# A change to a kernel

A Trainium2 kernel in raw Bass. Each change is traced through the code before it is run; then its result is given, and at the end why.

## The inputs

From the reference program:

~~~python
D_MODEL = 1024
BATCH = 1
SEQ = 256
DEPTH = 1
GRID_W = 64
CTX_LEN = 256
MLA_HEADS = 8
MLA_Q_RANK = 256
MLA_KV_RANK = 256
MLA_NOPE = 64
MLA_ROPE = 32
MLA_V = 64
MLA_SCALE = (MLA_NOPE + MLA_ROPE) ** -0.5
Q_BLOCK = 128
RET_HEADS = 4
RET_DK = 128
RET_DV = 128
RET_CHUNK = 128
D_FF = 2816
CONV_WIDTH = 3
ROPE_BASE = 10000.0
EPS = 1e-6
MLA_WIDTH = MLA_HEADS * MLA_V
RET_WIDTH = RET_HEADS * RET_DV
MIX_WIDTH = MLA_WIDTH + RET_WIDTH
IN_SIZES = (MLA_Q_RANK, MLA_KV_RANK, MLA_ROPE, RET_HEADS * RET_DK, RET_HEADS * RET_DK, RET_WIDTH, RET_WIDTH)
IN_SPLITS = tuple(int(v) for v in np.cumsum(IN_SIZES)[:-1])
IN_COLS = int(sum(IN_SIZES))
CHUNK = 64
D_MIX = D_MODEL
SWA_HEAD_DIM = 64
SWA_HEADS = (D_MIX // 2) // SWA_HEAD_DIM
SWA_KV_HEADS = 2
SWA_WIDTH = SWA_HEADS * SWA_HEAD_DIM
SWA_KV_WIDTH = SWA_KV_HEADS * SWA_HEAD_DIM
WINDOW = 128
WINDOW_CHUNKS = WINDOW // CHUNK
HGRN_HEAD_DIM = 128
HGRN_WIDTH = D_MIX - SWA_WIDTH
D_IN = sum(IN_SIZES_2)
MEM_LEN = 256
def setup_inputs(seed=0):
    out = dict(first_inputs(seed))
    for name, value in second_inputs(seed + 1).items():
        if name != "x":
            out[name + "_2"] = value
    return out
def setup_inputs(seed=0):
    import zlib
    import numpy as np
    out = dict(_drawn_inputs(seed))
    spreads = {}
    factors = {'g_norm1': 7.161,
     'g_q': 8.0,
     'g_kv': 8.0,
     'g_ret': 8.0,
     'g_norm2': 6.408,
     'conv_b': 6.005,
     'sinks_2': 64.0,
     'hgrn_lb_2': 5.966}
    for name, (base, spread) in spreads.items():
        noise = np.random.default_rng([zlib.crc32(name.encode()), seed]).standard_normal(out[name].shape)
        drawn = base * np.exp(spread * noise) if base else spread * noise
        out[name] = __import__('jax').numpy.asarray(drawn.astype(out[name].dtype))
    for name, factor in factors.items():
        out[name] = (out[name] * factor).astype(out[name].dtype)
    return out
~~~

## The kernel

This version passes the check below. Parts that the changes do not touch are left out, as marked.

~~~python
import math
from contextlib import ExitStack
import concourse.bass as bass
import numpy as np
from concourse import mybir
F32 = mybir.dt.float32
F32R = mybir.dt.float32r
U32 = mybir.dt.uint32
ALU = mybir.AluOpType
ACT = mybir.ActivationFunctionType
AX_X = mybir.AxisListType.X
P = 128
# ... lines 13 to 15 left out
TOK = T * P
# ... lines 17 to 84 left out
        seen = (k_chunk[None, :] <= q_chunk[:, None]) & (k_chunk[None, :] >= q_chunk[:, None] - 2)
        at = C_SWA + t * P
# ... lines 87 to 107 left out
SUMS_BESIDE = {**{(name, n): 1 for name in ("rv", "rg") for n in range(4)}, ("ukv1", 0): 14,
               ("wout1", 0): 1, ("wout1", 1): 1,
               **{(f"down{p}", n): 1 for p, n in ((0, 0), (0, 2), (0, 4), (0, 6), (0, 8), (0, 10), (1, 4), (1, 6))}}
# ... lines 111 to 113 left out
def plan_panels(a):
# ... lines 115 to 138 left out
    for p in range(2):
        add(f"down{p}", "rows", a["w_down"], 512 * p, 512, kt=KF)
# ... lines 141 to 162 left out
NORMS = [("x1", D, 1), ("ctx", D, 1), ("cq", 256, 1), ("ckv", 256, 1), ("ckvc", 256, 1), ("mem", D, 1),
         ("x2", D, 2), ("final", D, 4), ("mixpost", D, 2), ("xpre", D, 1), ("xpost", D, 2), ("ffnpre", D, 1),
# ... lines 165 to 171 left out
POWS = ["x1", "ctx", "cq", "ckv", "ckvc", "mem", "ret", "x2", "final", "hgrn",
# ... lines 173 to 176 left out
POW_COLS = {**{f"{name}{t}": 1 for name in ("mixpost", "xpost", "ffnpost") for t in range(T)}, "ret": 8, "hgrn": 8, "final": 4}
# ... lines 178 to 210 left out
def build(nc, a, const, out):
# ... lines 212 to 241 left out
    with ExitStack() as ctx:
        base = (nc.sbuf_base + 63) // 64 * 64
        at = [base]
# ... lines 245 to 262 left out
        fbuf = sb("fbuf", [P, 2, 2, TOK])
# ... lines 264 to 289 left out
        at[0] = prob_at
        rstate = sb("rstate", [P, 2, 512])
        rtmp = sb("rtmp", [P, 2, 512])
        at[0] = epoch
# ... lines 294 to 296 left out
        at[0] = c_parts_at
# ... lines 298 to 314 left out
        at[0] = shared
# ... lines 316 to 321 left out
        at[0] = after_hc
# ... lines 323 to 327 left out
        after_rows = at[0]
        at[0] = after_hc
        q_row = sb("q_row", [P, T, MLA_H, DQ])
        k_row = sb("k_row", [P, 2 * T, MLA_H // 2, DQ])
        V = sb("V", [P, 2 * T, MLA_H, 64])
        assert at[0] <= after_rows
        at[0] = after_rows
        rv_row = sb("rv_row", [P, T, 512])
        sgate = sb("sgate", [P, T, 512])
        decay_at = at[0]
        decay = sb("decay", [P, RH, T, TOK])
        after_ret = at[0]
        at[0] = decay_at
        kT1 = sb("kT1", [P, MLA_H // 2, 2 * TOK])
        assert at[0] <= after_ret
        at[0] = after_ret
        xi_b = sb("xi_b", [P, RH, TOK])
        xi = (xi_f, xi_b)
        bn = sb("bn", [P, T, RH, 6])
        mv = sb("mv", [P, T, RH, 2])
        at[0] = h_at
        rqT = sb("rqT", [P, RH, TOK])
        rkT = sb("rkT", [P, RH, TOK])
        qT = sb("qT", [P, MLA_H, TOK])
        at[0] = h_at
        kT0 = sb("kT0", [P, MLA_H // 2, 2 * TOK])
        kT = (kT0, kT1)
        at[0] = epoch + 4 * (C_END - C_E1 + 3 * D)
        act_hi = sb("act_hi", [P, KF, TOK], F32R)
        act_lo = sb("act_lo", [P, KF, TOK], F32R)
        conv = sb("conv", [P, 2, 2, 2, TOK])
        sg = sb("sg", [P, 2, 2, TOK])
        prod = sb("prod", [P, 2, 2, TOK])
        g_final = sb("g_final", [P, D])
        ffn_end = at[0]
        at[0] = epoch
        k3 = sb("k3", [P, C_END - C_E1])
        g_post = sb("g_post", [P, 3, D])
        hsq = sb("hsq", [P, T, HH])
        sinks = sb("sinks", [P, SWA_H])
        onorm = sb("onorm", [P, P])
        aqT = sb("aqT", [P, 4, TOK])
# ... lines 370 to 375 stand in the diff
        logf = sb("logf", [P, HH, TOK])
        cum = sb("cum", [P, HH, TOK])
        bmid = sb("bmid", [P, HH, TOK])
        e_b = sb("e_b", [P, HH, TOK])
        qd = sb("qd", [P, HH, TOK])
        kz_row = sb("kz_row", [P, T, 512])
        hi_row = sb("hi_row", [P, T, 512])
        hg = sb("hg", [P, T, 512])
        AT = sb("AT", [P, T, 512])
        state = sb("state", [P, 3, 512])
        end = at[0]
        at[0] = qs_at
        sxqT = sb("sxqT", [P, KD, TOK])
        at[0] = qs_at
        mix_row = sb("mix_row", [P, T, D])
        at[0] = end
        Vx = sb("Vx", [P, T, D])
        assert at[0] >= ffn_end
        KxT = sb("KxT", [P, KD, TOK])
        assert top[0] <= nc.sbuf_usable_end, (top[0], nc.sbuf_usable_end)
        bank = [ctx.enter_context(nc.psum_tensor(f"bank{i}", [P, 512], F32)) for i in range(8)]
        def sem(name):
            return ctx.enter_context(nc.semaphore(name))
        raw_landed = [sem(f"raw_landed{i}") for i in range(NRAW)]
        w_hi_ready = sem("w_hi_ready")
        unit_ready = sem("unit_ready")
        w_used = sem("w_used")
        filled = [sem(f"filled{i}") for i in range(8)]
        freed = [sem(f"freed{i}") for i in range(8)]
        act_step = sem("act_step")
        dve_step = sem("dve_step")
        in_c = sem("in_c")
        in_vec = sem("in_vec")
        in_conv = sem("in_conv")
        in_ident = sem("in_ident")
        in_sel = sem("in_sel")
        in_k1 = sem("in_k1")
        in_decay = sem("in_decay")
        in_mem = sem("in_mem")
        in_ctxx = sem("in_ctxx")
        in_x = [sem(f"in_x{t}") for t in range(T)]
        in_gate = sem("in_gate")
        gate_zero = sem("gate_zero")
        in_gains = sem("in_gains")
        in_k3 = sem("in_k3")
        in_post = sem("in_post")
        mhalf_ready = sem("mhalf_ready")
        rs12_ready = sem("rs12_ready")
        csilu_ready = sem("csilu_ready")
        acol_ready = sem("acol_ready")
        c_hi_ready = sem("c_hi_ready")
        c_lo_ready = sem("c_lo_ready")
        row_ready_act = sem("row_ready_act")
        xg_ready = sem("xg_ready")
        lb_in_ready = sem("lb_in_ready")
        lb_exp_ready = sem("lb_exp_ready")
        ssq_ready = sem("ssq_ready")
        var_ready = sem("var_ready")
        rstd_ready = sem("rstd_ready")
        row_ready = sem("row_ready")
        turn_hi = sem("turn_hi")
        turn_lo = sem("turn_lo")
        ret_row_ready = sem("ret_row_ready")
        wctx_ready = sem("wctx_ready")
        decay_ready = sem("decay_ready")
        decay_exp_ready = sem("decay_exp_ready")
        xi_ready = sem("xi_ready")
        qx_ready = sem("qx_ready")
        ret_out_ready = sem("ret_out_ready")
        q_row_ready = sem("q_row_ready")
        kpe_ready = sem("kpe_ready")
        nmax_ready = sem("nmax_ready")
        exp_ready = sem("exp_ready")
        pv_done = sem("pv_done")
        res_ready = sem("res_ready")
        conv_ready = sem("conv_ready")
        sg_ready = sem("sg_ready")
        xscale_ready = sem("xscale_ready")
        prod_ready = sem("prod_ready")
        act_hi_ready = sem("act_hi_ready")
        act_lo_ready = sem("act_lo_ready")
        f_ready = sem("f_ready")
        log_ready = sem("log_ready")
        cum_ready = sem("cum_ready")
        hexp_ready = sem("hexp_ready")
# ... lines 461 to 466 stand in the diff
        def ready(eng, name):
            b, n = place[name]
            eng.wait_ge(filled[b], n + 1)
        def emptied(eng, name):
            b, n = place[name]
            eng.wait_ge(freed[b], n + 1)
        def ps(name):
            return bank[place[name][0]]
        def free(ins, name):
            ins.then_inc(freed[place[name][0]], 1)
        def vec(name, k=None):
            g, c, n = VEC[name]
            return vcol[g][:, c:c + n] if k is None else vcol[g][:, c + k:c + k + 1]
        def multiplied(eng, i):
            group, _, last = group_of(ROUNDS[i])
            if last:
                ready(eng, ("o",) + group)
            else:
                eng.wait_ge(pv_done, sum(not group_of(r)[2] for r in ROUNDS[:i + 1]))
        vec_src = {}
        for vs in VEC_GROUPS:
            for name, n in vs:
                if name.startswith("conv_w"):
                    v = a["conv_w"][int(name[-1]), :]
                elif name == "hgrn_lb_2":
                    v = a[name].rearrange("l n -> (l n)")
                else:
                    v = a[name]
                vec_src[name] = v.rearrange("(r p) -> r p", p=P)
        def unit_view(t, u):
            _, _, nk, cols, _ = units[u]
            return t[:, 0:nk * cols]
        def sum_of(p):
            n = SUMMED.index(p) % 4
            return (modrow if n < 2 else late_sum)[:, n % 2, :]
        def gate_of(p):
            return gate[:, p // 8, 512 * (p % 2):512 * (p % 2) + 512]
        def released(eng, u):
            if u in ends:
                ready(eng, ("end", units[u][0]))
            else:
                eng.wait_ge(w_used, inner[u])
# ... lines 509 to 558 left out
        RES = {"wout": 4, "down": 8, "final": 10, "mixpost": 14, "xpost": 18, "ffnpost": 22}
# ... lines 560 to 570 left out
        def _(pe):
# ... lines 572 to 598 left out
            def panel(name, outs, step, before=None):
# ... lines 600 to 603 left out
                for u in units_of[name]:
# ... lines 605 to 624 left out
                    final = u == last_unit[name]
                    begin = u == first_unit[name]
                    for use in outs:
                        for kk in range(nk):
# ... lines 629 to 631 left out
                            ins = step(k, use, hi[:, kk, :], lo[:, kk, :], begin and kk == 0, final and kk == nk - 1)
                        if final:
                            fill(ins, use)
                    if not final:
# ... lines 636 to 640 left out
            def rows_steps(name, xh, xl, before=None, ctxT=None, b=None):
# ... lines 642 to 654 left out
                def step(k, use, hi, lo, first, last):
                    t = use[1]
                    sh, sl = (xh, xl) if t < T else ctxT
                    s = slice((t % T) * P, (t % T + 1) * P)
# ... lines 659 to 680 left out
            def turn(name, wait_src=None, pairs=None, banks=None):
# ... lines 682 to 689 left out
                if name in UNSCALED:
# ... lines 691 to 693 left out
                    for t in range(T):
                        if t:
                            keep_busy(ps(("turn", name, ps_[0]))[:, P:2 * P], BUSY.get(name, 0))
                        for p in ps_:
                            pe.wait_ge(res_ready, RES[BEFORE[name]] - 2 * T + 2 * t + p // 2 + 1)
# ... lines 699 to 870 left out
            def retention(ret_banks):
                for t in range(T):
# ... lines 873 to 876 left out
                    for d in range(2):
                        emptied(pe, ("rstate", d))
                        emptied(pe, ("rv", d))
                    pe.wait_ge(qx_ready, 2)
                    s = slice(t * P, (t + 1) * P)
                    for h in range(RH):
                        c = slice(h * P, (h + 1) * P)
                        pe.matmul(o[:, c], decay[:, h, 0, s], rv_row[:, 0, c], start=True, stop=False)
                        pe.matmul(o[:, c], decay[:, h, 1, s], rv_row[:, 1, c], start=False, stop=False)
                        pe.matmul(o[:, c], xi[0][:, h, s], rstate[:, 0, c], start=False, stop=False)
                        ins = pe.matmul(o[:, c], xi[1][:, h, s], rstate[:, 1, c], start=False, stop=True)
                    fill(ins, use)
            keys(0)
            four = [next_small() for _ in range(4)]
            for t in range(T):
                for g in range(2):
                    use = ("qT", t, g)
                    o = claim(use, four[2 * t + g])
                    pe.wait_ge(q_row_ready, t + 1)
                    for h in range(4):
                        ins = pe.transpose(o[0:DQ, h * P:(h + 1) * P], q_row[:, t, 4 * g + h, :], ident)
                    fill(ins, use)
            retention(four[0:2])
            turn_keys(0, four[2:4] * 2)
            keys(1)
            turn_keys(1, four[2:4] + four[0:2])
            def attend(kind, work=()):
                rounds = [r for r in ROUNDS if r[0] == kind]
                start = ROUND[rounds[0]]
                def score(r):
                    i = ROUND[r]
                    _, t, h = r
                    use = ("score",) + r
                    o = claim(use, SCORE_BANKS[kind][i % len(SCORE_BANKS[kind])])
                    s = slice(t * P, (t + 1) * P)
                    if kind == "mla":
                        if i == start:
                            keep_busy(o[:, 0:P], BUSY["score"])
                            for t_ in range(T):
                                for p in range(2):
                                    emptied(pe, ("qT", t_, p))
                            for p in range(2):
                                for t_ in range(2 * T):
# ... lines 920 to 927 stand in the diff
                        pe.matmul(o[:, 0:TOK], sxqT[:, 2 * h, s], KxT[:, 2 * h, :], start=True, stop=False)
                        ins = pe.matmul(o[:, 0:TOK], sxqT[:, 2 * h + 1, s], KxT[:, 2 * h + 1, :],
                                        start=False, stop=True)
                    fill(ins, use)
                def turn_probs(r):
                    i = ROUND[r]
                    use = ("probT",) + r
                    o = claim(use, TURN_BANKS[kind][i % len(TURN_BANKS[kind])])
                    if kind == "swa":
                        pe.wait_ge(exp_ready, i - start + 1)
                    else:
                        emptied(pe, ("score",) + r)
                    for j in range(key_tiles(kind, r[1])):
                        ins = pe.transpose(o[:, j * P:(j + 1) * P], prob_of(i)[:, j * P:(j + 1) * P], ident)
                    fill(ins, use)
                def times_values(r):
                    i = ROUND[r]
                    _, t, h = r
                    group, at_, last = group_of(r)
                    if at_ == 0:
                        claim(("o",) + group, 7)
                    o = ps(("o",) + group)
                    w = XD if kind == "x" else 64
                    emptied(pe, ("probT",) + r)
                    nk = key_tiles(kind, t)
                    for j in range(nk):
                        v = {"mla": lambda: V[:, j, h, :], "swa": lambda: av[:, j, 64 * (h // 4):64 * (h // 4) + 64],
                             "x": lambda: Vx[:, j, h * XD:(h + 1) * XD]}[kind]()
                        ins = pe.matmul(o[:, at_ * w:(at_ + 1) * w], probT[:, i % 2, j * P:(j + 1) * P], v,
                                        start=j == 0, stop=j == nk - 1)
                    if last:
                        fill(ins, ("o",) + group)
                    else:
                        ins.then_inc(pv_done, 1)
                work = iter(work)
                for n in range(AHEAD[kind]):
                    score(rounds[n])
                for n, r in enumerate(rounds):
                    if n + AHEAD[kind] < len(rounds):
                        score(rounds[n + AHEAD[kind]])
                    if n in WORK_FIRST[kind]:
                        next(work, None)
                    turn_probs(r)
# ... lines 971 to 998 left out
            def ffn(up, down, pre, gen):
# ... lines 1000 to 1005 left out
                for p in range(2):
                    steps = rows_steps(f"{down}{p}", act_hi, act_lo, None if p else before)
# ... lines 1008 to 1046 left out
            ffn("up", "down", "x2", 0)
# ... lines 1048 to 1058 left out
            def step(k, use, hi, lo, first, last):
                c = slice(use[1] * P, (use[1] + 1) * P)
# ... lines 1061 to 1065 left out
            def swa_work():
# ... lines 1067 to 1100 left out
                def outer(c, bank_):
# ... lines 1102 to 1105 left out
                    rows = slice((c % 2) * CH, (c % 2 + 1) * CH)
                    for h in range(HH):
                        f = slice(h * P, (h + 1) * P)
# ... lines 1109 to 1113 left out
                for t in range(T):
                    use = ("A", t)
                    o = claim(use, second + t)
                    for h in range(HH):
                        s = slice(t * P, (t + 1) * P)
                        ins = pe.matmul(o[:, h * P:(h + 1) * P], bmid[:, h, s], qd[:, h, s], start=True, stop=True)
                    fill(ins, use)
                yield
                next(wv0)
                yield
                outer(2, second)
                yield
                next(wv0)
                yield
                def hgrn_out(t, bank_):
                    use = ("ho", t)
                    o = claim(use, bank_)
                    emptied(pe, ("A", t))
                    emptied(pe, ("ih", t))
                    for c in range(2 * t + 1):
                        emptied(pe, ("kv", c))
                    pe.wait_ge(hd_ready, 4)
                    for h in range(HH):
                        f = slice(h * P, (h + 1) * P)
                        pe.matmul(o[:, f], AT[:, t, f], hi_row[:, t, f], start=h == 0, stop=False,
                                  skip_group_check=True)
                    for h in range(HH):
                        f = slice(h * P, (h + 1) * P)
                        for half in range(2):
                            c = 2 * t + half
                            if c:
                                rows = slice(half * CH, (half + 1) * CH)
                                ins = pe.matmul(o[rows, f], logf[:, h, c * CH:(c + 1) * CH], state[:, c - 1, f],
                                                start=False, stop=True, skip_group_check=True)
                    fill(ins, use)
                hgrn_out(0, second + 1)
                yield
                next(wv0)
                yield
                hgrn_out(1, second)
                yield
                run(wv0)
                yield
            swa = swa_work()
            for _ in range(LEAD["swa"]):
                next(swa)
# ... lines 1160 to 1165 stand in the diff
            turn("o2", lambda: mixed("swa", None), range(2), (6, 7))
            next(wv1)
            wout2_0 = rows_steps("wout2_0", hT_hi, hT_lo, turn_before("o2"), b=place[("wv0", 0)][0])
            next(wout2_0)
            turn("o2", lambda: pe.wait_ge(hgrn_out_ready, T), range(2, 4), (6, 7))
            run(wout2_0)
            rows_panel("wout2_1", hT_hi, hT_lo)
            next(wv1)
            turn("xpre", None, range(2), (6, 7))
            run(wv1)
            turn("xpre", None, range(2, 4), (6, 7))
            for p in range(2):
                cols_panel(f"wq{p}", hT_hi, hT_lo, turn_before("xpre"))
            for p in range(2):
                for j in range(2):
                    emptied(pe, (f"wk{p}", j))
                    emptied(pe, (f"wv{p}", j))
            def crossed(g):
                for t in range(T):
                    emptied(pe, ("o", "x", t, g))
            def x_work():
                for n in range(6):
                    yield
                turn("xo", lambda: crossed(0), range(2), (0, 3))
                yield
                next(wo0)
                yield
            xo_before = turn_before("xo")
            wo0 = rows_steps("wo0", hT_hi, hT_lo, xo_before, b=2)
            wo1 = rows_steps("wo1", hT_hi, hT_lo, xo_before, b=0)
            attend("x", x_work())
            next(wo0)
            turn("xo", lambda: crossed(1), range(2, 4), (4, 5))
            next(wo1)
            run(wo0)
            run(wo1)
            side[0] = 1
            gated_rows("ffnpre")
        @block.sync
        def _(sp):
            count = [0] * NRAW
            sp.dma_start(ident, const[:, C_ID:C_ID + P]).then_inc(in_ident, 16)
            for u, (name, k0, nk, cols, sources) in enumerate(units):
                slot = u % NRAW
                if u >= NRAW:
                    sp.wait_ge(unit_ready, u - NRAW + 1)
                dst = unit_view(raw[slot], u).rearrange("p (k n) -> p k n", k=nk)
                for c0, width, matrix, m0 in sources:
                    src = matrix[k0 * P:(k0 + nk) * P, m0:m0 + width].rearrange("(k p) n -> p k n", p=P)
                    sp.dma_start(dst[:, :, c0:c0 + width], src).then_inc(raw_landed[slot], 16)
                    count[slot] += 16
                landed[u] = count[slot]
                for group, done, at_unit in ((1, in_vec, NRAW - 1), (2, in_conv, first_unit["rq"] + 2),
                                             (3, in_conv, first_unit["rq"] + 2)):
                    if u == at_unit:
                        for name, _ in VEC_GROUPS[group]:
                            g, r, n = VEC[name]
                            sp.dma_start(vrow[g][r:r + n, :], vec_src[name]).then_inc(done, 16)
                for t in range(T):
                    if u == (4, 6)[t]:
                        sp.dma_start(res[:, t, :], a["x"][t * P:(t + 1) * P, :]).then_inc(in_x[t], 16)
                if u == first_unit["rq"]:
                    sp.dma_start(in_ctx[:, :, :], a["ctx"].rearrange("(t p) d -> p t d", p=P)).then_inc(in_ctxx, 16)
                if u == last_unit["qa"]:
                    sp.wait_ge(res_ready, RES["down"])
                    for n, g in enumerate(("g_mix_post_2", "g_x_post_2", "g_ffn_post_2")):
                        sp.dma_start(g_post[:, n, :], a[g].partition_broadcast(P)).then_inc(in_post, 16)
                if u == last_unit["ada3"] + 4:
                    sp.dma_start(lgam[:, :], a["ret_decay"].partition_broadcast(P)).then_inc(in_decay, 16)
                    sp.dma_start(k1[:, :], const[:, C_RCOS:C_E1]).then_inc(in_k1, 16)
                    sp.dma_start(g_ret[:, :], a["g_ret"].partition_broadcast(P)).then_inc(in_gains, 16)
                    sp.wait_ge(gate_zero, 1)
                    sp.dma_start(gate[0:1, 0, :], a["b_ada"][2 * D:3 * D].partition_broadcast(1)).then_inc(in_gate, 16)
                    sp.dma_start(gate[0:1, 1, :], a["b_ada"][5 * D:6 * D].partition_broadcast(1)).then_inc(in_gate, 16)
            for p in range(2):
                sp.wait_ge(res_ready, RES["ffnpost"] - 2 * T + 3 * p + 1)
                sp.dma_start(out[0, P * p:P * p + P, 512 * p:512 * p + 512],
                             res[:, p, 512 * p:512 * p + 512]).then_inc(stored, 16)
            sp.wait_ge(stored, 16 * 2 * T)
        @block.gpsimd
        def _(pool):
            pool.memset(mhalf[:, :], -0.5).then_inc(mhalf_ready, 1)
            pool.memset(gate[:, :, :], 0.0).then_inc(gate_zero, 1)
            pool.wait_ge(mhalf_ready, 1)
            for n, name in enumerate(POWS):
                r, c = (SLOT[name], 0) if name in SLOT else (SLOT[name[:-1] + "0"], 1)
                w = c + POW_COLS.get(name, T)
                pool.wait_ge(var_ready, n + 1)
                pool.tensor_tensor(rstd[:, r, c:w], var[:, r, c:w], mhalf[:, c:w], ALU.pow).then_inc(rstd_ready, 1)
        @block.scalar
        def _(act):
            steps = [0]
            def step(ins):
                steps[0] += 1
                ins.then_inc(act_step, 1)
            def settle():
                act.wait_ge(act_step, steps[0])
            fed = [0]
            def feed(name, held=0):
                feed_units(reach(last_unit[name] + 1 if name else 0, held))
            def feed_units(stop):
                while fed[0] < min(stop, len(units)):
                    u = fed[0]
                    fed[0] += 1
                    if summed[u]:
                        continue
                    n = split_of[u]
                    act.wait_ge(raw_landed[u % NRAW], landed[u])
                    if n >= NSPLIT:
                        released(act, split_units[n - NSPLIT])
                    act.activation(unit_view(w_hi[n % NSPLIT], u), unit_view(raw[u % NRAW], u),
                                   ACT.Copy).then_inc(w_hi_ready, 1)
            def feed_one(stop=None):
                n = fed[0]
                while summed[n]:
                    n += 1
                feed_units(n + 1 if stop is None else min(n + 1, stop))
            for name, _ in VEC_GROUPS[0]:
                g, r, n = VEC[name]
                act.dma_start(vrow[g][r:r + n, :], vec_src[name]).then_inc(in_c, 16)
            act.dma_start(k0[:, C_SEL:C_RCOS], const[:, C_SEL:C_RCOS]).then_inc(in_sel, 16)
            act.wait_ge(mhalf_ready, 1)
            act.activation(expsink[:, 0:1], mhalf[:, 0:1], ACT.Silu)
            squares = [0]
            def square(name, part, t, src):
                if squares[0]:
                    act.wait_ge(ssq_ready, squares[0])
                act.activation(junk[:, 0:src.shape[1]], src, ACT.Square,
                               accum_out=square_column(name, part, t)).then_inc(ssq_ready, 1)
                squares[0] += 1
            def scale_row(name, src, dst):
                act.wait_ge(rstd_ready, POW[name] + 1)
                act.activation(dst, src, ACT.Copy, scale=rstd[:, SLOT[name], 1:2]).then_inc(row_ready_act, 1)
            def turn(name, after=None, pairs=None):
# ... lines 1300 to 1304 left out
                for p in pairs or range(kt // 2):
# ... lines 1306 to 1309 left out
                    if name in SHIFTED:
                        emptied(act, use)
                        act.activation(dst, fbuf[:, p % 2, :, :], ACT.Copy).then_inc(turn_hi, 1)
# ... lines 1313 to 1322 left out
            def full(name, p):
# ... lines 1324 to 1329 left out
                for kk in range(2):
                    gain, shift = gain_shift(name, 2 * p + kk)
                    ins = act.activation(fbuf[:, p % 2, kk, :], ps(use)[:, kk * TOK:(kk + 1) * TOK], ACT.Identity,
# ... lines 1333 to 1491 left out
            def attend(kind, events={}):
# ... lines 1493 to 1496 left out
                def exponentials(r):
# ... lines 1498 to 1500 left out
                    src = fbuf[:, i % 2, 0, 0:n] if kind == "swa" else ps(("score",) + r)[:, 0:n]
# ... lines 1502 to 1539 left out
            def square_gated(panel_name, name, extra=False):
                for p in range(2):
# ... lines 1542 to 1547 left out
                    for t in range(T):
                        c = slice(512 * p, 512 * p + 512)
                        if extra and not p:
                            feed_one()
                        act.wait_ge(res_ready, RES[panel_name] - 2 * T + T * p + t + 1)
# ... lines 1553 to 1576 left out
                                       scale=vec("conv_w1", ch), bias=vec("conv_b", ch)).then_inc(conv_ready, 1)
                    if s:
                        feed_one(limit)
                emptied(act, (f"up{p}", 1))
                act.activation(sg[:, p % 2, :, :], conv[:, p % 2, 1, :, :], ACT.Silu).then_inc(sg_ready, 1)
                feed_one(limit)
                act.wait_ge(prod_ready, p + 1)
                act.activation(act_hi[:, 2 * p:2 * p + 2, :], prod[:, p % 2, :, :], ACT.Copy).then_inc(act_hi_ready, 1)
            square_gated("down", "final", True)
            feed_units(last_unit["wk1"] + 1)
            act.wait_ge(rs12_ready, 1)
            act.activation(mix_row[:, 1, :], row[:, 1, :], ACT.Copy, scale=rs12[:, 1:2]).then_inc(row_ready_act, 1)
            turn("mix", "wk1")
            act.wait_ge(res_ready, RES["down"])
            act.dma_start(k3[:, :], const[:, C_E1:C_END]).then_inc(in_k3, 16)
            feed("wk1")
            act.dma_start(sinks[:, :], a["sinks_2"].partition_broadcast(P)).then_inc(in_post, 16)
            for j in range(2):
                halves_of(("wk1", j), KxT[:, 4 + 2 * j:6 + 2 * j, :])
            act.dma_start(onorm[:, :], a["hgrn_onorm_2"].partition_broadcast(P)).then_inc(in_post, 16)
            feed("fh")
            for j in range(2):
                use = ("fh", j)
                ready(act, use)
                free(act.activation(kk_[:, 2 * j:2 * j + 2, :], ps(use)[:, :].rearrange("p (h t) -> p h t", h=2),
                                    ACT.Sigmoid), use)
            feed("qa")
            act.wait_ge(f_ready, 1)
            act.activation(logf[:, :, :], logf[:, :, :], ACT.Ln).then_inc(log_ready, 1)
            for j in range(2):
                halves_of(("qa", j), aqT[:, 2 * j:2 * j + 2, :])
            feed("qh")
            for j in range(2):
                use = ("qh", j)
                ready(act, use)
                free(act.activation(qs[:, 2 * j:2 * j + 2, :], ps(use)[:, :].rearrange("p (h t) -> p h t", h=2),
                                    ACT.Silu), use)
            feed("kva")
            use = ("kva", 1)
            ready(act, use)
            free(act.activation(avT[:, :], ps(use)[:, 0:TOK], ACT.Copy), use)
            use = ("kva", 0)
# ... lines 1619 to 1625 stand in the diff
            act.activation(qd[:, :, :], bmid[:, :, :], ACT.Exp).then_inc(hexp_ready, 1)
            act.activation(e_b[:, :, :], bmid[:, :, :], ACT.Exp, scale=-1.0).then_inc(hexp_ready, 1)
            act.wait_ge(in_post, 16 * 5)
            def decay_last():
                act.wait_ge(cum_ready, 2)
                act.activation(logf[:, :, :], logf[:, :, :], ACT.Exp).then_inc(hexp_ready, 1)
            def decay_first():
                act.wait_ge(hd_ready, 2)
                act.activation(e_b[:, :, :], cum[:, :, :], ACT.Exp).then_inc(hexp_ready, 1)
            def copy_row(name, dst):
                use = (name, 0)
                ready(act, use)
                free(act.activation(dst[:, 0, :], ps(use)[:, :], ACT.Copy), use)
            def copy_kz():
                for t in range(T):
                    use = ("kz", t)
                    ready(act, use)
                    free(act.activation(kz_row[:, t, :], ps(use)[:, :], ACT.Copy), use)
            def squares_of(t):
                use = ("ho", t)
                ready(act, use)
                for h in range(HH):
                    if HH * t + h == 0:
                        act.wait_ge(ssq_ready, squares[0])
                    j = (HH * t + h) * P
                    act.activation(junk[:, j:j + P], ps(use)[:, h * P:(h + 1) * P], ACT.Square,
                                   accum_out=hsq[:, t, h:h + 1]).then_inc(hsq_ready, 1)
            def open_gate():
                for t in range(T):
                    emptied(act, ("gh", t))
                act.activation(hg[:, :, :], hg[:, :, :], ACT.Silu).then_inc(hg_ready, 1)
            attend("swa", {1: [decay_last], 2: [decay_first], 3: [lambda: copy_row("ih", hi_row)],
                           6: [copy_kz], 7: [lambda: copy_row("gh", hg)], 13: [lambda: squares_of(0)],
                           15: [open_gate, lambda: squares_of(1), lambda: copy_row("wv0", Vx[:, :, 0:512])]})
            turn("o2", None, range(2))
            act.wait_ge(hsq_ready, T * HH)
            prepare("wout2_0", 3)
            turn("o2", None, range(2, 4))
            def square_out(panel_name, name):
                for p in range(2):
                    feed(f"{panel_name}{p}", 2 * p)
                    for t in range(T):
                        ready(act, (f"{panel_name}{p}", t))
                        square(name, p, t, ps((f"{panel_name}{p}", t))[:, :])
            def square_res(name, after):
                for t in range(T):
                    act.wait_ge(res_ready, RES[after] - 2 * T + 2 * (t + 1))
# ... lines 1673 to 1715 left out
            for p in range(2):
                act.wait_ge(res_ready, RES["ffnpost"] - 2 * T + p + 2)
# ... lines 1718 to 1720 left out
        def _(dve):
# ... lines 1722 to 1753 left out
            def feed_units(stop):
                while fed[0] < min(stop, len(units)):
                    u = fed[0]
                    fed[0] += 1
                    if summed[u]:
# ... lines 1759 to 1761 left out
                        accumulate(u, range(k0 + 1, k0 + nk) if units[u - 1][0].startswith("down") else None)
                        continue
                    if units[u][0].startswith("down") and u + 1 < len(units) and summed[u + 1]:
# ... lines 1765 to 1796 left out
            def turn(name, after=None, pairs=None, events={}):
# ... lines 1798 to 1801 left out
                def full(p):
# ... lines 1803 to 1809 left out
                    for kk in range(2):
                        gain, shift = gain_shift(name, 2 * p + kk)
                        src = ps(use)[:, kk * TOK:(kk + 1) * TOK]
                        ins = dve.tensor_scalar(fbuf[:, p % 2, kk, :], src, gain, shift, ALU.mult, ALU.add)
                    free(ins, use)
                def rest(p):
# ... lines 1816 to 1818 left out
                    if scaled:
                        dve.tensor_tensor(l, fbuf[:, p % 2, :, :], h.bitcast(F32), ALU.subtract).then_inc(turn_lo, 1)
# ... lines 1821 to 1863 left out
            def gain_column(n, scale, g, uses, k=slice(0, KD)):
# ... lines 1865 to 1881 left out
            gain_column(0, modc[:, 8:16], "g_norm1", [("spread", 0), ("spread", 2)], slice(0, KD // 2))
# ... lines 1883 to 1886 left out
            gain_column(0, modc[:, 8:16], "g_norm1", [("spread", 1), ("spread", 3)], slice(KD // 2, KD))
# ... lines 1888 to 2079 left out
            def attend(kind, events={}):
# ... lines 2081 to 2083 left out
                def maxima(r):
# ... lines 2085 to 2089 left out
                    if kind == "swa":
# ... lines 2091 to 2093 left out
                        s = fbuf[:, i % 2, 0, 0:n]
# ... lines 2095 to 2156 left out
            tmp = fbuf[:, :, :, :].rearrange("p a b c -> p (a b c)")
            def gated(name, g):
                for p in range(2):
                    feed(f"{name}{p}", p)
                    for t in range(T):
                        use = (f"{name}{p}", t)
                        ready(dve, use)
                        if name == "down":
# ... lines 2165 to 2168 left out
                        c = slice(512 * p, 512 * p + 512)
# ... lines 2170 to 2172 left out
                        dve.tensor_tensor(res[:, t, c], res[:, t, c], o, ALU.add).then_inc(res_ready, 1)
                        if name == "down":
                            dve.wait_ge(res_ready, RES["down"] - 2 * T + T * p + t + 1)
# ... lines 2176 to 2178 left out
            def prenorm(name, after, ahead=None):
# ... lines 2180 to 2182 left out
                dve.wait_ge(res_ready, RES[after])
# ... lines 2184 to 2194 left out
                feed(f"up{p}")
                ahead = "down0" if p == NFF - 1 else f"up{p + 1}"
                limit = reach(last_unit[ahead] + 1)
                for s in range(2):
                    use = (f"up{p}", s)
                    ready(dve, use)
                    dve.wait_ge(conv_ready, 4 * p + 2 * s + 2)
                    for j in range(2):
                        u = ps(use)[:, j * TOK:(j + 1) * TOK]
                        o = conv[:, p % 2, s, j, :]
                        ch = KF * s + 2 * p + j
                        step(dve.scalar_tensor_tensor(o[:, 1:TOK], u[:, 0:TOK - 1], vec("conv_w0", ch), o[:, 1:TOK],
                                                      ALU.mult, ALU.add))
                    settle()
                    for j in range(2):
                        u = ps(use)[:, j * TOK:(j + 1) * TOK]
                        o = conv[:, p % 2, s, j, :]
                        ch = KF * s + 2 * p + j
                        ins = dve.scalar_tensor_tensor(o[:, 0:TOK - 1], u[:, 1:TOK], vec("conv_w2", ch), o[:, 0:TOK - 1],
                                                       ALU.mult, ALU.add)
                    free(ins, use)
                feed_units(min(fed[0] + 1, limit))
                emptied(dve, (f"up{p}", 0))
                dve.wait_ge(sg_ready, p + 1)
                dve.tensor_tensor(prod[:, p % 2, :, :], conv[:, p % 2, 0, :, :], sg[:, p % 2, :, :],
                                  ALU.mult).then_inc(prod_ready, 1)
                feed_units(min(fed[0] + 1, limit))
                dve.wait_ge(act_hi_ready, p + 1)
                dve.tensor_tensor(act_lo[:, 2 * p:2 * p + 2, :], prod[:, p % 2, :, :],
                                  act_hi[:, 2 * p:2 * p + 2, :].bitcast(F32), ALU.subtract).then_inc(act_lo_ready, 1)
            dve.wait_ge(in_gains, 32)
            gated("down", 1)
            feed_units(first_unit["wk1"] + 3)
            variance("final")
            dve.wait_ge(rstd_ready, POW["final"] + 1)
            dve.tensor_tensor(rs12[:, :], rstd[:, SLOT["final"], 0:T], rstd[:, SLOT["final"], T:2 * T],
                              ALU.mult).then_inc(rs12_ready, 1)
            dve.wait_ge(rs12_ready, 1)
            dve.wait_ge(xg_ready, 4)
            dve.tensor_scalar(mix_row[:, 0, :], row[:, 0, :], rs12[:, 0:1], None, ALU.mult).then_inc(row_ready, 1)
            feed_units(last_unit["wk1"] + 1)
            turn("mix", "wk1")
            for t in range(T):
# ... lines 2238 to 2243 stand in the diff
            for j in range(2):
                emptied(dve, ("fh", j))
            for h in range(HH):
                step(dve.tensor_scalar(logf[:, h, :], kk_[:, h, :], lbc[:, 5, h:h + 1], lbc[:, 4, h:h + 1],
                                       ALU.mult, ALU.add))
            settle()
            dve.tensor_scalar(kk_[:, :, :], logf[:, :, :], -1.0, 1.0, ALU.mult, ALU.add).then_inc(f_ready, 1)
            feed("qa")
            dve.wait_ge(in_k3, 16)
            dve.wait_ge(log_ready, 1)
            for h in range(HH):
                c = C_SCAN - C_E1
                step(dve.tensor_tensor_scan(cum[:, h, :], k3[:, c:c + TOK], logf[:, h, :], 0.0, ALU.mult, ALU.add))
            settle()
            def by_chunk(x):
                return x[:, :, :].rearrange("p h (c j) -> p (h c) j", j=CH)
            def at_position(j):
                return by_chunk(cum)[:, :, j:j + 1].broadcast_to([P, HH * 4, CH])
            feed_units(last_unit["qh"] + 1)
            dve.tensor_tensor(by_chunk(bmid), by_chunk(cum), at_position(CH // 2 - 1), ALU.subtract).then_inc(cum_ready, 1)
            feed_units(first_unit["kva"] + 1)
            dve.tensor_tensor(by_chunk(logf), at_position(CH - 1), by_chunk(cum), ALU.subtract).then_inc(cum_ready, 1)
            feed("qh")
            feed("kva")
            use = ("av",)
            ready(dve, use)
            free(dve.tensor_copy(av[:, :, :], ps(use)[:, 0:TOK].rearrange("p (t d) -> p t d", t=T)), use)
            def q_mid():
                for j in range(2):
                    emptied(dve, ("qh", j))
                dve.wait_ge(hexp_ready, 2)
                dve.scalar_tensor_tensor(qd[:, :, :], qs[:, :, :], HG_SCALE, qd[:, :, :], ALU.mult,
                                         ALU.mult).then_inc(hd_ready, 1)
            def k_mid():
                dve.wait_ge(f_ready, 1)
                dve.tensor_tensor(bmid[:, :, :], kk_[:, :, :], e_b[:, :, :], ALU.mult).then_inc(hd_ready, 1)
            def k_last():
                dve.wait_ge(hexp_ready, 3)
                dve.tensor_tensor(kk_[:, :, :], kk_[:, :, :], logf[:, :, :], ALU.mult).then_inc(hd_ready, 1)
            def q_first():
                dve.wait_ge(hexp_ready, 4)
                dve.wait_ge(hd_ready, 3)
                dve.scalar_tensor_tensor(logf[:, :, :], qs[:, :, :], HG_SCALE, e_b[:, :, :], ALU.mult,
# ... lines 2287 to 2297 left out
            def states(chunks):
                for c in chunks:
# ... lines 2300 to 2303 left out
                    else:
                        emptied(dve, ("kv", c - 1))
                        for h in range(HH):
                            f = slice(h * P, (h + 1) * P)
# ... lines 2308 to 2340 left out
            def postnorm(name, panel_name, n):
                def times_gain(p, t, n=n):
                    use = (f"{panel_name}{p}", t)
                    c = slice(512 * p, 512 * p + 512)
# ... lines 2345 to 2352 left out
                for t in range(T):
# ... lines 2354 to 2360 left out
                    for p in range(2):
                        half = slice(512 * p, 512 * p + 512)
                        emptied(dve, (f"{panel_name}{p}", t))
                        dve.scalar_tensor_tensor(res[:, t, half], row[:, t, half], rstd[:, r, t:t + 1],
                                                 res[:, t, half], ALU.mult, ALU.add).then_inc(res_ready, 1)
# ... lines 2366 to 2424 left out
~~~

## The check

Each version is built for the chip and then run in the instruction-level simulator with its race detector on. The run must end, and the outputs must be finite and agree with the reference within bounds. A version can fail by a data race, a semaphore race, a deadlock, NaN or inf, wrong values, a read of memory that it has not written, or a refusal by the build. The simulator fills memory that was never written with NaN and refuses most reads of bytes that still belong to an earlier tile.

## Change 1, to the kernel above

~~~diff
--- before.py
+++ after.py
@@ -370,6 +370,7 @@
         akT = sb("akT", [P, 2, TOK])
         av = sb("av", [P, T, P])
         avT = sb("avT", [P, TOK])
+        akz = (akT, fbuf[:, :, 1, :])
         qs_at = at[0]
         qs = sb("qs", [P, HH, TOK])
         kk_ = sb("kk_", [P, HH, TOK])
@@ -461,6 +462,7 @@
         hd_ready = sem("hd_ready")
         hsq_ready = sem("hsq_ready")
         hgrn_out_ready = sem("hgrn_out_ready")
+        akz_zero = sem("akz_zero")
         hg_ready = sem("hg_ready")
         stored = sem("stored")
         place, uses = {}, [0] * 8
@@ -920,8 +922,7 @@
                                     emptied(pe, ("kT", p, t_))
                         ins = pe.matmul(o[:, :], qT[0:DQ, h, s], kT[h // 4][0:DQ, h % 4, :], start=True, stop=True)
                     elif kind == "swa":
-                        b = slice(64 * (h % 2), 64 * (h % 2) + 64)
-                        ins = pe.matmul(o[:, 0:(t + 1) * P], aqT[b, h // 2, s], akT[b, h // 4, 0:(t + 1) * P],
+                        ins = pe.matmul(o[:, 0:(t + 1) * P], aqT[:, h // 2, s], akz[h % 2][:, h // 4, 0:(t + 1) * P],
                                         start=True, stop=True)
                     else:
                         emptied(pe, (f"wq{h // 2}", h % 2))
@@ -1160,6 +1161,7 @@
             for j in range(2):
                 emptied(pe, ("qa", j))
                 emptied(pe, ("kva", j))
+            pe.wait_ge(akz_zero, 2)
             attend("swa", swa)
             wv1 = rows_steps("wv1", memT_hi, memT_lo, b=4)
             next(wv1)
@@ -1619,7 +1621,7 @@
             ready(act, use)
             for g in range(2):
                 for half in range(2):
-                    ins = act.activation(akT[64 * half:64 * half + 64, g, :], ps(use)[64 * g:64 * g + 64, 0:TOK],
+                    ins = act.activation(akz[half][64 * half:64 * half + 64, g, :], ps(use)[64 * g:64 * g + 64, 0:TOK],
                                          ACT.Copy)
             free(ins, use)
             act.wait_ge(cum_ready, 1)
@@ -2238,6 +2240,8 @@
                 dve.tensor_scalar(res[:, t, :], row[:, t, :], rstd[:, SLOT["final"], t:t + 1], None,
                                   ALU.mult).then_inc(res_ready, 1)
             feed("wk1")
+            dve.memset(akz[0][64:128, :, :], 0.0).then_inc(akz_zero, 1)
+            dve.memset(akz[1][0:64, :, :], 0.0).then_inc(akz_zero, 1)
             dve.memset(AT[:, :, :], 0.0).then_inc(dve_step, 1)
             steps[0] += 1
             feed("fh")
~~~

### Trace

1. Hunks in order.
 - `akz = (akT, fbuf[:, :, 1, :])`: a Python pair of [P, 2, 256] views, with no new SBUF.
 - `akz_zero`: one more semaphore.
 - The swa score matmul takes all 128 rows of `aqT[:, h // 2, s]` against `akz[h % 2][:, h // 4, 0:(t + 1) * P]`. It used a 64-row band before.
 - PE gains `pe.wait_ge(akz_zero, 2)` before `attend("swa", swa)`.
 - The ACT copies out of `("kva", 0)` write `akz[half][64 * half:64 * half + 64, g, :]`.
 - DVE gains two memsets, on `akz[0][64:128]` and `akz[1][0:64]`, after `feed("wk1")`.

2. Values. For h=0, the stationary is `aqT[:, 0, s]`, with head 0 in rows 0-63 and head 1 in rows 64-127. The moving operand is `akT[:, 0, ...]`, with key in rows 0-63 and zero in rows 64-127. For h=3, it is `aqT[:, 1, s]` against `fbuf[:, 0, 1, ...]`: zero in rows 0-63, key in rows 64-127, so head 3 only. For h=7, g=1: `fbuf[:, 1, 1, ...]`. ACT reads PSUM rows 64g, as before. The old band product equals the new sum plus exact zeros, since `aqT` is finite and fully written by `halves_of(("qa", j), ...)` for j=0,1.

3. Coverage. akT: rows 0-63 come from ACT half 0 with g=0,1, rows 64-127 from memset 1. fbuf slot 1: rows 64-127 from ACT half 1, rows 0-63 from memset 2. For t=1 the matmul reads 256 columns, and both writers cover 0:TOK. Nothing is left unwritten.

4. Legality. The memset starts at partitions 64 and 0 with 64 partitions each, in SBUF. Output o[:, 0:256] fp32 is half a bank. Contraction 128 fits the array. Both matmul operands are plain F32, and the later dims of the fbuf view step inside a partition, as the Trainium skill's SBUF page demands. One more semaphore joins a list below the 256 on the core, of which some are reserved.

5. Does the akT memset strike live phase data? `act_hi` starts at epoch + 4*(C_END - C_E1 + 3*D). akT begins 32+32+512+4096 bytes past that same point, so it lies inside act_hi, which spans 22*1024 bytes. Its readers are the down matmuls on PE and DVE's own act_lo subtraction. DVE has passed `gated("down", 1)`, whose `ready(dve, use)` covers down0 and down1 for both t. Matmuls complete in program order by the tensor-engine page, so all reads of act_hi are over. The overlap is closed.

6. Does the fbuf memset strike a live fbuf reader? Earlier users are the turns and `tmp` in `gated`. In `gated`, DVE adds into res and then waits on `res_ready` for "down", so those reads are finished. In a SHIFTED turn ACT reads fbuf for the hi half, and the lo subtraction consumes that hi result. The wait for it stands in lines left out, but the subtraction cannot be right without it. After `turn("mix", "wk1")` on DVE no printed ACT instruction reads fbuf before the swa exponentials. Any leftover read is DVE's own, ahead of the memset, and DVE's waits on `res_ready` for "down" cover it.

7. ACT's write of fbuf rows 64-127 follows `ready(act, use)` on kva. The kva panel consumes mix's hi and lo halves, so it stands after DVE's writes of the lo halves and, through them, after the older fbuf work. The memsets touch other partitions, so they need no order against the ACT copies.

8. Who uses fbuf during swa? `s = fbuf[:, i % 2, 0, 0:n]` in maxima and the same slice in `exponentials`: third index 0, n at most 256. The keys sit at third index 1, so round i=0 uses [0,0] and i=1 uses [1,0], never [.,1]. Could `tmp`, which spans everything, be used for the HGRN output between rounds? Lines 2308-2340 are left out. Nothing printed there touches it.

9. Semaphore and deadlock. DVE increments `akz_zero` twice, nothing clears it, and the only wait is for 2, so no other increments can meet it. The memsets stand behind DVE's `feed("wk1")` and its earlier waits, none of which needs PE's swa work. `emptied(pe, ("kva", 0))` waits for ACT's last of four copies. ACT completes in order, so both halves have landed.

10. Reuse after swa. `turn("o2")` is on PE after `attend`, and ACT or DVE write fbuf for a turn only from its filled bank, so the score matmuls are done. Postnorm's scratch follows the wout2 panels, also behind PE. The `x` scores read sxqT and KxT, not fbuf.

11. Weighing: every printed access is ordered and values are unchanged. The riskiest access is the key copy living in fbuf slot 1 beside the live score rows, closed by the third index 0 in `s = fbuf[:, i % 2, 0, 0:n]`. The remaining doubt is a use of fbuf in the omitted HGRN lines. The forecast is a pass.

Verdict before the run: it passes the check (chance of passing: 85 in 100).

### Result

The version passed the check. It also gave the right result on a Trainium2 chip.

## Why change 1 passed

A near version failed with a data race:

~~~text
RaceCondition: Serialization hazard (Pool instruction with Q7 core 4 writing SBUF partitions 64-79 then Pool instruction with Q7 core 0 writing SBUF partitions 64-79): the earlier instruction is Pool instruction #16 and engine Pool is only synchronized with Pool instructions through #15 when the current instruction issues; two Q7 cores both reading, or both writing, the same 16 SBUF partitions at the same time can corrupt data and hang the Pool engine (seen on trn2 hardware). Make the Pool engine wait for the earlier instruction's completion before it issues the current one.
Earlier instruction:
[cut]
~~~

From that version to this one:

~~~diff
--- before.py
+++ after.py
@@ -1255,8 +1255,4 @@
                 pool.wait_ge(var_ready, n + 1)
                 pool.tensor_tensor(rstd[:, r, c:w], var[:, r, c:w], mhalf[:, c:w], ALU.pow).then_inc(rstd_ready, 1)
-                if name == "final":
-                    pool.wait_ge(res_ready, RES["down"])
-                    pool.memset(akz[0][64:128, :, :], 0.0).then_inc(akz_zero, 1)
-                    pool.memset(akz[1][0:64, :, :], 0.0).then_inc(akz_zero, 1)
         @block.scalar
         def _(act):
@@ -2245,4 +2241,6 @@
                                   ALU.mult).then_inc(res_ready, 1)
             feed("wk1")
+            dve.memset(akz[0][64:128, :, :], 0.0).then_inc(akz_zero, 1)
+            dve.memset(akz[1][0:64, :, :], 0.0).then_inc(akz_zero, 1)
             dve.memset(AT[:, :, :], 0.0).then_inc(dve_step, 1)
             steps[0] += 1
~~~

The easiest place to break was the zeroing of the two half bands, `akz[0][64:128, :, :]` and `akz[1][0:64, :, :]`. It must avoid older data, be complete before the score matmuls, and suit the engine that runs it. Here `dve.memset(...)` does it after `gated("down", 1)` and the mix turn. `pe.wait_ge(akz_zero, 2)` orders PE behind it, and the live swa rows use `fbuf[:, i % 2, 0, 0:n]`, never third index 1.

The near version put the memsets on Pool after the "final" `ALU.pow`. By the message, Q7 core 4 and then core 0 write partitions 64-79 with no Pool wait for the earlier instruction's completion between. The pair is likely that pow, an operand starting at partition 0, then the memset starting at 64, whose core 0 begins at 64. `pool.wait_ge(res_ready, RES["down"])` waits on DVE's residual adds, not on the pow's `rstd_ready`.

The deciding rule, from the message, is that Pool must wait for its earlier instruction before a different core writes the same 16 partitions. In this version the printed Pool operands all start at partition 0, so each core keeps its own partitions, and the memsets run on DVE, which has no Q7 cores.

The trace in hindsight. The forecast was right. Steps 3, 5, 8 and 9 decided it: both bands are covered, act_hi's readers are finished, live score rows use third index 0, and the wait for 2 matches two increments. Recounted: akT starts 32+32+512+4096 = 4672 bytes past act_hi's start, inside its 22*1024. Steps 6, 7, 8 and 10 rested partly on left-out lines: the turn's waits, the panel operands, the HGRN lines and postnorm's scratch. The pass settles those doubts for the simulator's checks, and the chip run gave the right result. The trace did not ask what the choice of DVE over Pool avoids.

To carry over. When a fill of a partition band such as 64:128 is placed on Pool beside operands that start at partition 0, check that Pool waits for the earlier instruction's completion; when the band lies in a shared buffer, also check which index the live users take.
